# A change to a kernel

A Trainium2 kernel in Tile for eight cores. Each change is traced through the code before it is run; then its result is given, and at the end why.

## The inputs

From the reference program:

~~~python
D_MODEL = 2048
BATCH = 1
SEQ = 256
DEPTH = 1
CHUNK = 64
EPS = 1e-6
SSM_EXPAND = 2
D_INNER = SSM_EXPAND * D_MODEL
SSM_HEAD_DIM = 64
SSM_HEADS = D_INNER // SSM_HEAD_DIM
SSM_GROUPS = 8
SSM_HPG = SSM_HEADS // SSM_GROUPS
SSM_STATE = 128
SSM_CONV = 4
CONV_DIM = D_INNER + 2 * SSM_GROUPS * SSM_STATE
ATTN_HEAD_DIM = 128
ATTN_Q_HEADS = 16
ATTN_KV_HEADS = 4
ATTN_QPK = ATTN_Q_HEADS // ATTN_KV_HEADS
ATTN_SCALE = ATTN_HEAD_DIM ** -0.5
IDX_HEADS = 16
IDX_HEAD_DIM = 64
IDX_SCALE = (IDX_HEAD_DIM ** -0.5) * (IDX_HEADS ** -0.5)
TOPK_MAX = 256
Q_BLOCK = 128
N_BRANCHES = 2
D_FF = 2 * D_MODEL
FFN_CONV = 3
IN_SPLITS = (D_INNER, CONV_DIM, SSM_HEADS,
             ATTN_Q_HEADS * ATTN_HEAD_DIM, ATTN_KV_HEADS * ATTN_HEAD_DIM, ATTN_KV_HEADS * ATTN_HEAD_DIM,
             IDX_HEADS * IDX_HEAD_DIM, IDX_HEAD_DIM, IDX_HEADS,
             N_BRANCHES * D_MODEL)
D_IN_PROJ = sum(IN_SPLITS)
kernel_name = "hybrid_ssd_dsa_gated_sandwich"
~~~

The reference program's inputs, by name, type and shape, before any split over the cores:

~~~text
x: bfloat16 [1, 256, 2048]
norm_mix_pre: bfloat16 [1, 2048]
norm_mix_post: bfloat16 [1, 2048]
norm_ffn_pre: bfloat16 [1, 2048]
norm_ffn_post: bfloat16 [1, 2048]
w_in: bfloat16 [1, 2048, 18576]
b_gate: bfloat16 [1, 4096]
conv_xbc_w: bfloat16 [1, 4, 6144]
conv_xbc_b: bfloat16 [1, 6144]
dt_bias: bfloat16 [1, 64]
a_log: bfloat16 [1, 64]
d_skip: bfloat16 [1, 64]
ssm_norm: bfloat16 [1, 4096]
w_ssm_out: bfloat16 [1, 4096, 2048]
w_attn_out: bfloat16 [1, 2048, 2048]
w_mix_out: bfloat16 [1, 2048, 2048]
w_up: bfloat16 [1, 2048, 8192]
conv_ffn_w: bfloat16 [1, 3, 8192]
conv_ffn_b: bfloat16 [1, 8192]
w_down: bfloat16 [1, 4096, 2048]
~~~

## The kernel

This version passes the check below. Parts that the changes do not touch are left out, as marked.

~~~python
from concourse import mybir
import concourse.bass as bass
BF = mybir.dt.bfloat16
F32 = mybir.dt.float32
ALU = mybir.AluOpType
AF = mybir.ActivationFunctionType
AX = mybir.AxisListType
G = [list(range(8))]
EPS = 1e-6
NEG = -1e30
GONE = -3e38
SCALE = 128 ** -0.5
O_Z, O_X, O_B, O_C, O_DT = 0, 4096, 8192, 9216, 10240
O_Q, O_K, O_V = 10304, 12352, 12864
O_QI, O_KI, O_WI, O_G = 13376, 14400, 14464, 14480
def input_shard_spec():
    return {}
def exchange(tc, out, in_, pattern, kind, sizes=None, stream=None):
    kw = {kind: pattern}
    if sizes:
        kw["sizes"] = sizes
    with tc.collective(replica_groups=G, shared_outs=[out], sems=1, stream=stream) as cc:
        (recv,) = cc.sems
        inc = cc.remote_dma_broadcast_einops(out, in_, remote_sem=recv, **kw)
        cc.wait_inc(recv, inc, acquire=[out])
def kernel(tc, ins, outs):
    nc = tc.nc
    out = outs[0]
    V, S, P, T = nc.vector, nc.scalar, nc.gpsimd, nc.tensor
# ... lines 30 to 35 left out
    ):
        def ps(shape=(128, 2, 256), dt=F32, name="ps"):
            return pp.tile(list(shape), dt, name=name, tag="ps")
        def wt(name):
            return wp.tile([128, 16, 256], BF, name=name, tag="w")
        def tmp(name):
            return wk.tile([128, 256], F32, name=name, tag="f1", bufs=6)
        def b8(name, shape=(128, 16, 256)):
            return big.tile(list(shape), BF, name=name, tag="b8", bufs=5)
        last = []
        def dma(out, in_):
            return nc.sync.dma_start(out=out, in_=in_)
        def after(d, ins):
            tc.add_manual_dep(d.ins, ins.ins.name, mybir.DependencyInfo(mybir.DependencyClass.Sync, mybir.DependencyReason.DATA),
                              reason="an exchange goes first")
        def load(out, in_, ahead=2):
            d = dma(out=out, in_=in_)
            if len(last) >= ahead + 3:
                tc.add_manual_dep(d.ins, last[-ahead].ins.name, mybir.DependencyInfo(mybir.DependencyClass.Sync, mybir.DependencyReason.DATA),
                                  reason="bounded load queue")
            last.append(d)
        pid = nc.sync.partition_id()
        w_in = ins["w_in"][0]
        rows_pre = cst.tile([16, 128], BF, name="rows_pre")
        dma(out=rows_pre[:], in_=ins["norm_mix_pre"][0].rearrange("(k p) -> k p", p=128))
        x_sb = b8("x_sb", (128, 2, 2048))
        for tt in range(2):
            for hf in range(2):
                dma(out=x_sb[:, tt, hf * 1024:(hf + 1) * 1024],
                    in_=ins["x"][0, tt * 128:(tt + 1) * 128, hf * 1024:(hf + 1) * 1024])
        def wcols(dst, lo, n, lo2=None):
            load(out=dst, in_=w_in[:, bass.ds(lo, n)].rearrange("(k p) c -> p k c", p=128))
        def wrows(name, src, k0):
            t = wt(name)
            load(out=t[:], in_=src[k0 * 128:(k0 + 16) * 128, bass.ds(pid * 256, 256)].rearrange("(k p) c -> p k c", p=128))
            return t
        cxw = cst.tile([8, 6, 128], BF, name="cxw")
        cfw = cst.tile([8, 8, 128], BF, name="cfw")
        bgr = cst.tile([2, 256], BF, name="bgr")
        prow = cst.tile([24, 128], BF, name="prow")
        dtb = cst.tile([128, 1], BF, name="dtb")
        alog = cst.tile([128, 1], BF, name="alog")
        dsk = cst.tile([128, 4], BF, name="dsk")
        adm = cst.tile([32, 256], F32, name="adm")
        admt = nc.inline_tensor(_admissible(), name="adm_table")
        x_own = cst.tile([128, 2, 256], BF, name="x_own")
# ... lines 82 to 86 left out
        def flat(ap):
            return ap.rearrange("p a b -> p (a b)")
        def rows(lo, n, src):
            return lambda: dma(out=prow[lo:lo + n, :], in_=src.rearrange("(t p) -> t p", p=128))
# ... lines 91 to 115 left out
        def few(n):
            for _ in range(min(n, len(small))):
                small.pop(0)()
# ... lines 119 to 157 left out
        xfin = cst.tile([128, 2, 256], BF, name="xfin")
        gfin = cst.tile([128, 256], BF, name="gfin")
        dma(out=xfin[:], in_=ins["x"][0].rearrange("(T q) (b f) -> (q b) T f", T=2, b=8)[bass.ds(pid * 128, 128)])
        dma(out=gfin[:], in_=ins["norm_ffn_post"][0].rearrange("(b f) -> b f", b=8).unsqueeze(0).to_broadcast([16, 8, 256]))
        wu, wd = [], []
        def load_up(j, hf, behind=None):
            t = wt(f"wu{j}{hf}")
            load(out=t[:], in_=ins["w_up"][0, :, bass.ds(pid * 512 + 4096 * hf + 256 * j, 256)].rearrange("(k p) c -> p k c", p=128))
            if behind is not None:
                after(last[-1], behind)
            wu.append(t)
        def load_down(j, behind=None):
            t = wp.tile([128, 2, 2048], BF, name=f"wd{j}", tag="w")
            load(out=t[:], in_=ins["w_down"][0, bass.ds(pid * 512 + 256 * j, 256), :].rearrange("(k p) c -> p k c", p=128))
            if behind is not None:
                after(last[-1], behind)
            wd.append(t)
        load_up(0, 0)
        idb = cst.tile([128, 128], BF, name="idb")
        P.memset(idb[:], 1.0)
        P.affine_select(out=idb[:], in_=idb[:], pattern=[[-1, 128]], compare_op=ALU.is_equal, fill=0.0, base=0, channel_multiplier=1)
        mhalf = cst.tile([128, 2], F32, name="mhalf")
        P.memset(mhalf[:], -0.5)
        warm = cst.tile([128, 2], F32, name="warm")
        S.activation(out=warm[:], in_=mhalf[:], func=AF.Tanh)
        with tc.manual_schedule(engines={mybir.EngineType.PE}):
            def rsqrt2(ms, name):
                r = cst.tile([128, 2], F32, name=name)
                P.tensor_tensor(out=r[:], in0=ms, in1=mhalf[:], op=ALU.pow)
                return r
            def bcast_rows(rs, tts=(0, 1)):
                n, lo = len(tts), tts[0]
                h = wk.tile([128, 2], BF, name="bch")
                l = wk.tile([128, 2], F32, name="bcl")
                hf = wk.tile([128, 2], F32, name="bchf")
                P.tensor_copy(h[:, 0:n], rs[:, lo:lo + n])
                P.tensor_copy(hf[:, 0:n], h[:, 0:n])
                P.tensor_tensor(out=l[:, 0:n], in0=rs[:, lo:lo + n], in1=hf[:, 0:n], op=ALU.subtract)
                dgs = []
                for c in range(n):
                    for m, v in enumerate((hf, l)):
                        dg = wk.tile([128, 128], BF, name="dg", bufs=4)
                        V.tensor_scalar(out=dg[:], in0=idb[:], scalar1=v[:, c:c + 1], scalar2=None, op0=ALU.mult)
                        dgs.append(dg)
                return dgs
            def bcast_cols(dgs, name):
                p = ps((128, len(dgs) * 64), F32, name)
                for i, dg in enumerate(dgs):
                    T.matmul(p[:, (i // 2) * 128:(i // 2 + 1) * 128], lhsT=onesm[:], rhs=dg[:], start=(i % 2 == 0), stop=(i % 2 == 1))
                return p
            def bcast(rs, name):
                return bcast_cols(bcast_rows(rs), name)
            with tc.manual_schedule(engines={mybir.EngineType.DVE, mybir.EngineType.Activation, mybir.EngineType.Pool}):
                sqp = cst.tile([128, 2, 4], F32, name="sqp")
                msx = cst.tile([128, 2], F32, name="msx")
                rsx = cst.tile([128, 2], F32, name="rsx")
                gpre = cst.tile([128, 16], F32, name="gpre")
# ... lines 215 to 221 left out
                junks = [big.tile([128, 2048], BF, name="junk", tag="b4", bufs=4) for _ in range(2)]
                def sq_act(tt, lo, hi, c):
                    S.activation(out=junks[tt][:, lo:hi], in_=x_sb[:, tt, lo:hi], func=AF.Square, accum_out=sqp[:, tt, c:c + 1])
                def sq_dve(tt, lo, hi, c):
                    V.scalar_tensor_tensor(out=junks[tt][:, lo:hi], in0=x_sb[:, tt, lo:hi], scalar=1.0, in1=x_sb[:, tt, lo:hi],
                                           op0=ALU.mult, op1=ALU.mult, accum_out=sqp[:, tt, c:c + 1])
                def scale_rows(tt):
                    V.tensor_reduce(out=msx[:, tt:tt + 1], in_=sqp[:, tt, :], axis=AX.X, op=ALU.add)
                    V.tensor_scalar(out=msx[:, tt:tt + 1], in0=msx[:, tt:tt + 1], scalar1=1.0 / 2048, scalar2=EPS, op0=ALU.mult, op1=ALU.add)
                    P.tensor_tensor(out=rsx[:, tt:tt + 1], in0=msx[:, tt:tt + 1], in1=mhalf[:, 0:1], op=ALU.pow)
                def xs_half(tt, hf):
                    V.tensor_scalar(out=xs[:, tt, hf * 1024:(hf + 1) * 1024], in0=x_sb[:, tt, hf * 1024:(hf + 1) * 1024],
                                    scalar1=rsx[:, tt:tt + 1], scalar2=None, op0=ALU.mult)
                def turn(tt):
                    for b in range(8):
                        if tt == 0:
                            tps.append(ps((128, 2, 256), BF, "tpx"))
                        for k in range(2):
                            T.transpose(tps[b][:, k, tt * 128:(tt + 1) * 128], xs[:, tt, (2 * b + k) * 128:(2 * b + k + 1) * 128], idb[:])
# ... lines 241 to 262 left out
                idf = cst.tile([128, 128], F32, name="idf")
                P.tensor_copy(idf[:], idb[:])
                onesm = cst.tile([128, 128], BF, name="onesm")
                P.memset(onesm[:], 1.0)
                onesb = cst.tile([128, 1], BF, name="onesb")
                P.memset(onesb[:], 1.0)
                sel4 = cst.tile([128, 32], F32, name="sel4")
# ... lines 270 to 273 left out
                selp = cst.tile([32, 224], BF, name="selp")
                P.memset(selp[:], 1.0)
                P.affine_select(out=selp[:], in_=selp[:], pattern=[[-1, 224]], compare_op=ALU.is_equal, fill=0.0, base=96, channel_multiplier=1)
                selh = cst.tile([128, 8, 128], BF, name="selh")
# ... lines 278 to 282 left out
                ntri = cst.tile([128, 128], BF, name="ntri")
                P.memset(ntri[:], 0.0)
                P.affine_select(out=ntri[:], in_=ntri[:], pattern=[[1, 128]], compare_op=ALU.is_ge, fill=NEG, base=0, channel_multiplier=-1)
                e16 = cst.tile([16, 16, 8], F32, name="e16")
                P.memset(e16[:], 1.0)
                P.affine_select(out=e16[:], in_=e16[:], pattern=[[1, 16], [0, 8]], compare_op=ALU.is_equal, fill=0.0, base=0, channel_multiplier=-1)
                csk = cst.tile([72, 256], BF, name="csk")
                P.memset(csk[:], 0.0)
            def proj(w, name, cts=(0, 1)):
                p = ps(name=name)
                for ct in cts:
                    for k in range(16):
                        T.matmul(p[:, ct, :], lhsT=w[:, k, ct * 128:(ct + 1) * 128], rhs=xT[:, k, :], start=(k == 0), stop=(k == 15))
                return p
            xc = cst.tile([128, 6, 256], BF, name="xc")
            cx = cst.tile([128, 6, 8], F32, name="cx")
            accs = {}
            zg = cst.tile([128, 4, 256], BF, name="zg")
            def conv_first(p, pt):
                for ct in range(2):
                    t = pt * 2 + ct
                    accs[t] = tmp("acc")
                    S.activation(out=accs[t][:], in_=p[:, ct, :], func=AF.Identity, scale=cx[:, t, 3:4], bias=cx[:, t, 4:5])
            def conv_taps(p, pt):
                def one(i, ct):
                    t, d = pt * 2 + ct, 3 - i
                    V.scalar_tensor_tensor(out=accs[t][:, d:256], in0=p[:, ct, 0:256 - d], scalar=cx[:, t, i:i + 1], in1=accs[t][:, d:256],
                                           op0=ALU.mult, op1=ALU.add)
                return [(lambda i=i, ct=ct: one(i, ct)) for i in (2, 1, 0) for ct in range(2)]
            ths = {}
            def conv_tanh(pt):
                for ct in range(2):
                    t = pt * 2 + ct
                    ths[t] = tmp("th")
                    S.activation(out=ths[t][:], in_=accs[t][:], func=AF.Tanh)
            def conv_out(pt):
                def one(t):
                    V.scalar_tensor_tensor(out=xc[:, t, :], in0=ths[t][:], scalar=1.0, in1=accs[t][:], op0=ALU.add, op1=ALU.mult)
                return [(lambda t=t: one(t)) for t in (2 * pt, 2 * pt + 1)]
            zth = {}
            def z_tanh(p, i):
                for ct in range(2):
                    zth[i, ct] = tmp("thz")
                    S.activation(out=zth[i, ct][:], in_=p[:, ct, :], func=AF.Tanh, scale=0.5)
            def z_out(p, i):
                def one(ct):
                    V.scalar_tensor_tensor(out=zg[:, 2 * i + ct, :], in0=zth[i, ct][:], scalar=1.0, in1=p[:, ct, :], op0=ALU.add, op1=ALU.mult)
                return [(lambda ct=ct: one(ct)) for ct in range(2)]
            def half(p, w, ct, ks=range(16)):
                for k in ks:
                    T.matmul(p[:, ct, :], lhsT=w[:, k, ct * 128:(ct + 1) * 128], rhs=xT[:, k, :], start=(k == 0), stop=(k == 15))
            with tc.manual_schedule(engines={mybir.EngineType.DVE, mybir.EngineType.Activation}):
# ... lines 335 to 344 left out
                L = slice(64, 72)
                sm = cst.tile([128, 4], F32, name="sm")
# ... lines 347 to 349 left out
                qs = cst.tile([128, 8, 32], BF, name="qs", tag="c1", bufs=6)
                qw = cst.tile([2, 8, 32], BF, name="qw")
                S.activation(out=qs[:], in_=p0[:, 0, :].rearrange("p (s t) -> p s t", s=8), func=AF.Copy)
                V.tensor_copy(qw[:], p0[96:98, 1, :].rearrange("p (s t) -> p s t", s=8))
                qr = cst.tile([128, 8, 32], BF, name="qr", tag="c1", bufs=6)
                qwr = cst.tile([2, 8, 32], BF, name="qwr")
# ... lines 356 to 362 left out
                kk = cst.tile([128, 256], BF, name="kk")
# ... lines 364 to 366 left out
                dtv = cst.tile([128, 256], F32, name="dtv")
# ... lines 368 to 375 left out
                csf = cst.tile([128, 256], F32, name="csf")
                V.tensor_tensor_scan(out=csf[L, :], data0=adt[L, :], data1=adt[L, :], initial=0.0, op0=ALU.add, op1=ALU.bypass)
                hi = cst.tile([128, 2, 256], BF, name="hi", tag="c1", bufs=6)
# ... lines 379 to 402 left out
                wcol = cst.tile([128, 4], F32, name="wcol")
                V.tensor_copy(wcol[:], pw[:])
                rr = []
                for h in range(2):
                    r = cst.tile([128, 2, 256], F32, name="rr", tag="c2", bufs=4)
# ... lines 408 to 425 left out
                work = cst.tile([32, 256], F32, name="work")
                V.tensor_tensor(out=work[:], in0=psc[:], in1=adm[:], op=ALU.add)
                mx = cst.tile([32, 8], F32, name="mx")
                def topk(n):
                    V.max(out=mx[:], in_=work[:])
                    if fill:
                        fill.pop(0)()
                    V.match_replace(out=work[:], in_to_replace=mx[:], in_values=work[:], imm_value=GONE)
                    if fill:
                        fill.pop(0)()
# ... lines 436 to 444 left out
                ncs = cst.tile([128, 2, 8], F32, name="ncs")
                dtT = cst.tile([128, 2, 8], F32, name="dtT")
                E = big.tile([128, 8, 384], BF, name="E", tag="s6", bufs=2)
                def decay(h):
                    p = ps((128, 384), F32, "pe")
                    T.matmul(p[:, 0:256], lhsT=selh[0:72, h, :], rhs=csk[:], start=True, stop=False)
                    T.matmul(p[:, 256:384], lhsT=selh[0:72, h, :], rhs=csk[:, 128:256], start=False, stop=False)
                    T.matmul(p[:, 0:128], lhsT=idb[:], rhs=ntri[:], start=False, stop=False)
                    T.matmul(p[:, 256:384], lhsT=idb[:], rhs=ntri[:], start=False, stop=True)
                    S.activation(out=E[:, h, 0:256], in_=p[:, 0:256], func=AF.Exp, bias=ncs[:, 0, h:h + 1])
                    S.activation(out=E[:, h, 256:384], in_=p[:, 256:384], func=AF.Exp, bias=ncs[:, 1, h:h + 1])
# ... lines 456 to 461 left out
                xdt = cst.tile([128, 2, 8, 64], BF, name="xdt", tag="c2", bufs=4)
                def x_turn(st):
                    p = ps((128, 8, 64), BF, "pxt")
                    for j in range(4):
                        T.transpose(p[:, 2 * j:2 * j + 2, :].rearrange("p a b -> p (a b)"), xc[:, 2 + j, st * 128:(st + 1) * 128], idb[:])
                    return lambda: V.tensor_tensor(out=xdt[:, st], in0=p[:], in1=dtT[:, st, :].unsqueeze(2).to_broadcast([128, 8, 64]), op=ALU.mult)
# ... lines 468 to 470 left out
                cbm = cst.tile([128, 384], BF, name="cbm")
# ... lines 472 to 476 left out
                M = big.tile([128, 8, 384], BF, name="M", tag="s6", bufs=2)
                def cbe(q):
                    return lambda: V.tensor_tensor(out=M[:, 2 * q:2 * q + 2, :], in0=E[:, 2 * q:2 * q + 2, :],
                                                   in1=cbm[:].unsqueeze(1).to_broadcast([128, 2, 384]), op=ALU.mult)
# ... lines 481 to 489 left out
                mneg = cst.tile([32, 256], BF, name="mneg")
                V.tensor_scalar(out=mneg[:], in0=work[:], scalar1=-2e38, scalar2=NEG, op0=ALU.is_gt, op1=ALU.mult)
                mall = big.tile([32, 8, 256], BF, name="mall", tag="b4", bufs=4)
# ... lines 493 to 501 left out
                dskf = cst.tile([128, 4], F32, name="dskf")
# ... lines 503 to 507 left out
                prm = cst.tile([128, 24], F32, name="prm")
                V.tensor_copy(prm[:], pp2[:, 0:24])
                bgh = cst.tile([128, 2, 2], F32, name="bgh")
# ... lines 511 to 514 left out
                cf = cst.tile([128, 8, 8], F32, name="cf")
                V.tensor_copy(cf[:], pcf[:])
                qT = cst.tile([128, 2, 256], BF, name="qT", tag="c1", bufs=6)
                p6 = ps(name="p6")
                half(p6, w6, 0)
                yz = cst.tile([128, 4, 256], F32, name="yz")
                sq = cst.tile([128, 4, 256], BF, name="sq", tag="c2", bufs=4)
                for j in range(4):
                    p = ps((128, 256), F32, "py")
# ... lines 524 to 538 left out
                msg = cst.tile([128, 2], F32, name="msg")
# ... lines 540 to 546 left out
                kT = cst.tile([128, 256], BF, name="kT")
                vv = cst.tile([128, 2, 128], BF, name="vv")
                prg = bcast(rsg, "prg")
                ys = cst.tile([128, 4, 256], BF, name="ys", tag="c2", bufs=4)
# ... lines 551 to 560 left out
                gt = cst.tile([128, 2, 2, 256], BF, name="gt")
                def gate(b, p):
                    for ct in range(2):
                        S.activation(out=gt[:, b, ct, :], in_=p[:, ct, :], func=AF.Tanh, scale=0.5, bias=bgh[:, ct, b:b + 1])
                aT = cst.tile([128, 2, 256], BF, name="aT", tag="c1", bufs=6)
                stt = cst.tile([128, 4, 3], F32, name="stt")
# ... lines 567 to 578 left out
                for q in range(4):
                    n, s, p = 128 * (q % 2 + 1), stt[:, q, :], pls[q]
                    pe = wk.tile([128, 256], BF, name="pexp", bufs=4)
# ... lines 582 to 588 left out
                for h in range(2):
                    ptp = ps((128, 3, 128), BF, "ptp")
                    pT = wk.tile([128, 3, 128], BF, name="pT")
# ... lines 592 to 613 left out
                xo = cst.tile([128, 2, 256], BF, name="xo", tag="c1", bufs=6)
# ... lines 615 to 620 left out
            with tc.manual_schedule(engines={mybir.EngineType.DVE, mybir.EngineType.Activation}):
                xg2 = b8("xg2", (128, 2, 16, 128))
                def turn_x(tt):
                    tp2 = [ps((128, 8, 128), BF, "tpx2") for b in range(2)]
                    for b in range(2):
                        for k in range(8):
                            T.transpose(tp2[b][:, k, :], x_sb[:, tt, (8 * b + k) * 128:(8 * b + k + 1) * 128], idb[:])
                    def dve(lo):
                        V.tensor_tensor(out=xg2[:, tt, lo:lo + 4, :], in0=tp2[0][:, lo:lo + 4],
                                        in1=prm[:, R_G2 + lo:R_G2 + lo + 4].unsqueeze(2).to_broadcast([128, 4, 128]), op=ALU.mult)
                    def act(k):
                        k += 8
                        S.activation(out=xg2[:, tt, k, :], in_=tp2[k // 8][:, k % 8, :], func=AF.Identity, scale=prm[:, R_G2 + k:R_G2 + 1 + k])
                    return dve, act
                ggp = cst.tile([128, 2], F32, name="ggp")
                V.scalar_tensor_tensor(out=ggp[:], in0=prm[:, R_GP:R_GP + 2], scalar=0.5, in1=prm[:, R_G2O:R_G2O + 2], op0=ALU.mult, op1=ALU.mult)
                gph = cst.tile([128, 2], F32, name="gph")
                V.tensor_scalar(out=gph[:], in0=prm[:, R_GP:R_GP + 2], scalar1=0.5, scalar2=None, op0=ALU.mult)
                stv = cst.tile([128, 2, 3], BF, name="stv")
# ... lines 640 to 642 left out
                epsv = cst.tile([128, 3], F32, name="epsv")
                V.memset(epsv[:], 0.0)
                V.memset(epsv[:, 0:1], EPS / 8)
                carry = cst.tile([128, 4, 2, 2], F32, name="carry")
                V.memset(carry[:], 0.0)
                def tk(tt):
                    return slice(tt * 128, (tt + 1) * 128)
                def two(ap):
                    return ap.rearrange("p (a b) -> p a b", a=2)
                mg = []
                def merge(tt):
                    p = ps((128, 2, 128), F32, "psm")
                    for ct in range(2):
                        for n, (i, r, j) in enumerate((i, r, j) for i in range(2) for r in range(8) for j in range(2)):
                            k = 4 * r + 2 * i + j
                            T.matmul(p[:, ct, :], lhsT=ws[k // 16][:, k % 16, ct * 128:(ct + 1) * 128],
                                     rhs=yall[i][:, r, j * 256 + tt * 128:j * 256 + tt * 128 + 128], start=(n == 0), stop=(n == 31))
                    m2 = tmp("m2")
                    V.scalar_tensor_tensor(out=two(m2[:]), in0=gt[:, 0, :, tk(tt)], scalar=1.0, in1=p[:], op0=ALU.add, op1=ALU.mult)
                    pa = ps((128, 2, 128), F32, "pa")
                    for ct in range(2):
                        for k in range(16):
                            T.matmul(pa[:, ct, :], lhsT=wa[:, k, ct * 128:(ct + 1) * 128],
                                     rhs=aall[:, k // 2, (k % 2) * 256 + tt * 128:(k % 2) * 256 + tt * 128 + 128], start=(k == 0), stop=(k == 15))
                    m1 = tmp("m1")
                    V.scalar_tensor_tensor(out=two(m1[:]), in0=gt[:, 1, :, tk(tt)], scalar=1.0, in1=pa[:], op0=ALU.add, op1=ALU.mult)
                    mm = wk.tile([128, 256], BF, name="mm")
                    m = V.tensor_tensor(out=mm[:], in0=m1[:], in1=m2[:], op=ALU.add)
                    mga = big.tile([128, 8, 256], BF, name="mga", tag="b4", bufs=4)
                    exchange(tc, mga[:], mm[:], "R p f -> S p R f", "repeat", stream=f"m{tt}")
                    mg.append(mga)
                    return m
                pm, moa, sa = [], [], []
                moe = cst.tile([128, 2, 256], F32, name="moe", tag="c2", bufs=4)
                mosq = cst.tile([128, 2, 256], BF, name="mosq", tag="c1", bufs=6)
                moxm = cst.tile([128, 2, 256], BF, name="moxm", tag="c1", bufs=6)
                s3 = cst.tile([128, 2, 3], F32, name="s3")
                su = cst.tile([128, 2, 3], F32, name="su")
                rs1 = cst.tile([128, 2], F32, name="rs1")
                rs2 = cst.tile([128, 2], F32, name="rs2")
                t2 = cst.tile([128, 2], F32, name="t2")
                r1b = cst.tile([128, 256], BF, name="r1b")
                r2b = cst.tile([128, 256], F32, name="r2b")
                def mix(tt, ct):
                    if ct == 0:
                        pm.append(ps((128, 2, 128), F32, f"pm{tt}"))
                    for k in range(16):
                        T.matmul(pm[tt][:, ct, :], lhsT=wm[:, k, ct * 128:(ct + 1) * 128],
                                 rhs=mg[tt][:, k // 2, (k % 2) * 128:(k % 2) * 128 + 128], start=(k == 0), stop=(k == 15))
                def mo_parts(tt):
                    S.activation(out=mosq[:, :, tk(tt)], in_=pm[tt][:], func=AF.Square, scale=0.5 * 2048 ** -0.5)
                    V.scalar_tensor_tensor(out=moxm[:, :, tk(tt)], in0=pm[tt][:], scalar=0.5 / 2048, in1=xo[:, :, tk(tt)], op0=ALU.mult, op1=ALU.mult)
                def mo_sums(tt):
                    p = ps((128, 3), F32, "ps1")
                    for ct in range(2):
                        T.matmul(p[:, 0:2], lhsT=mosq[:, ct, tk(tt)], rhs=stv[:, ct, 0:2], start=(ct == 0), stop=(ct == 1))
                    for ct in range(2):
                        T.matmul(p[:, 2:3], lhsT=moxm[:, ct, tk(tt)], rhs=stv[:, ct, 2:3], start=(ct == 0), stop=(ct == 1))
                    return p
                def mo_stats(tt, p):
                    d = V.tensor_tensor(out=s3[:, tt, :], in0=p[:], in1=epsv[:], op=ALU.add)
                    sa.append(cst.tile([128, 8, 3], F32, name=f"sa{tt}"))
                    exchange(tc, sa[tt][:], s3[:, tt, :], "R p f -> S p R f", "repeat", stream=f"st{tt}")
                    return d
                def mo_gather(tt, behind=None):
                    mog = wk.tile([128, 2, 128], BF, name="mog")
                    if tt == 0:
                        V.tensor_tensor(out=mog[:], in0=pm[tt][:], in1=ggp[:].unsqueeze(2).to_broadcast([128, 2, 128]), op=ALU.mult)
                    else:
                        for ct in range(2):
                            a = S.activation(out=mog[:, ct, :], in_=pm[tt][:, ct, :], func=AF.Identity, scale=ggp[:, ct:ct + 1])
                            after(a, behind)
                    moa.append(big.tile([128, 8, 256], BF, name="moa", tag="b4", bufs=4))
                    exchange(tc, moa[tt][:], mog[:].rearrange("p a b -> p (a b)"), "R p f -> S p R f", "repeat", stream=f"g{tt}")
                def mo_keep(tt):
                    for ct in range(2):
                        S.activation(out=moe[:, ct, tk(tt)], in_=pm[tt][:, ct, :], func=AF.Identity, scale=gph[:, ct:ct + 1])
                def scale1(tt):
                    V.tensor_reduce(out=su[:, tt, :], in_=sa[tt][:].rearrange("p r f -> p f r"), axis=AX.X, op=ALU.add)
                    P.tensor_tensor(out=rs1[:, tt:tt + 1], in0=su[:, tt, 0:1], in1=mhalf[:, 0:1], op=ALU.pow)
                def scale1_rows(tt):
                    dgb = wk.tile([128, 128], BF, name="dgb")
                    V.tensor_scalar(out=dgb[:], in0=idb[:], scalar1=rs1[:, tt:tt + 1], scalar2=None, op0=ALU.mult)
                    p = ps((128, 128), F32, "pr1")
                    T.matmul(p[:], lhsT=onesm[:], rhs=dgb[:], start=True, stop=True)
                    V.tensor_copy(r1b[:, tk(tt)], p[:])
                def scale2(tt):
                    o, r = t2[:, tt:tt + 1], rs1[:, tt:tt + 1]
                    V.tensor_tensor(out=o, in0=su[:, tt, 1:2], in1=r, op=ALU.mult)
                    V.scalar_tensor_tensor(out=o, in0=su[:, tt, 2:3], scalar=2.0, in1=o, op0=ALU.mult, op1=ALU.add)
                    V.scalar_tensor_tensor(out=o, in0=o, scalar=r, in1=msx[:, tt:tt + 1], op0=ALU.mult, op1=ALU.add)
                    P.tensor_tensor(out=rs2[:, tt:tt + 1], in0=o, in1=mhalf[:, 0:1], op=ALU.pow)
                def scale2_rows(tt, dgs):
                    p = bcast_cols(dgs, "prs2")
                    S.activation(out=r2b[:, tk(tt)], in_=p[:], func=AF.Copy)
                h2 = b8("h2", (128, 2, 16, 128))
                def residual(tt, lo, n, V=V):
                    o, m = h2[:, tt, lo:lo + n, :], moa[tt][:].rearrange("p r (c t) -> p (r c) t", c=2)[:, lo:lo + n, :]
                    V.tensor_tensor(out=o, in0=m, in1=r1b[:, tk(tt)].unsqueeze(1).to_broadcast([128, n, 128]), op=ALU.mult)
                    V.tensor_tensor(out=o, in0=o, in1=xg2[:, tt, lo:lo + n, :], op=ALU.add)
                act = cst.tile([128, 4, 256], BF, name="act", tag="c2", bufs=4)
                pu, us, ua, ge = {}, {}, {}, {}
                def up(tt, j, ks, hfs=(0, 1)):
                    if (tt, j) not in pu:
                        pu[tt, j] = ps((128, 2, 128), F32, f"pu{tt}{j}")
                    for hf in hfs:
                        for k in ks:
                            T.matmul(pu[tt, j][:, hf, :], lhsT=wu[(j // 2) * 2 + hf][:, k, (j % 2) * 128:(j % 2) * 128 + 128], rhs=h2[:, tt, k, :],
                                     start=(k == 0 and hf == 0), stop=(k == 15 and hf == 1))
                def conv_in(tt, j):
                    u = us[tt, j] = wk.tile([128, 2, 130], F32, name="u", bufs=4)
                    S.activation(out=u[:, :, 0:2], in_=carry[:, j], func=AF.Copy)
                    V.tensor_tensor(out=u[:, :, 2:130], in0=pu[tt, j][:], in1=r2b[:, tk(tt)].unsqueeze(1).to_broadcast([128, 2, 128]), op=ALU.mult)
                    a = ua[tt, j] = tmp("ua")
                    for hf in range(2):
                        t = 4 * hf + j
                        S.activation(out=a[:, tk(hf)], in_=u[:, hf, 2:130], func=AF.Identity, scale=cf[:, t, 2:3], bias=cf[:, t, 3:4])
                    if tt == 0:
                        S.activation(out=carry[:, j], in_=u[:, :, 128:130], func=AF.Copy)
                def conv_taps2(tt, j):
                    u, a = us[tt, j], ua[tt, j]
                    for i in (1, 0):
                        V.scalar_tensor_tensor(out=a[:, 0:128], in0=u[:, 0, i:128 + i], scalar=cf[:, j, i:i + 1], in1=a[:, 0:128], op0=ALU.mult, op1=ALU.add)
                    if (tt, j) == (1, 3):
                        for i in (1, 0):
                            V.scalar_tensor_tensor(out=a[:, 128:256], in0=u[:, 1, i:128 + i], scalar=cf[:, 4 + j, i:i + 1], in1=a[:, 128:256], op0=ALU.mult, op1=ALU.add)
                    m = tmp("ma") if (tt, j) != (1, 3) else None
                    for i in (1, 0) if m is not None else ():
                        P.tensor_tensor(out=m[:, tk(i)], in0=u[:, 1, i:128 + i], in1=cf[:, 4 + j, i:i + 1].to_broadcast([128, 128]), op=ALU.mult)
                        P.tensor_tensor(out=a[:, 128:256], in0=m[:, tk(i)], in1=a[:, 128:256], op=ALU.add)
                    ge[tt, j] = tmp("ge")
                    S.activation(out=ge[tt, j][:, 0:128], in_=a[:, 0:128], func=AF.Gelu_apprx_tanh)
                def glu(tt, j):
                    V.tensor_tensor(out=act[:, j, tk(tt)], in0=ge[tt, j][:, 0:128], in1=ua[tt, j][:, 128:256], op=ALU.mult)
                mlast = merge(0)
                load_up(1, 1, mlast)
                fd, fa = turn_x(0)
                fd(0)
                fd(4)
                for k in range(8):
                    fa(k)
                merge(1)
                mix(0, 0)
                mix(0, 1)
                mo_parts(0)
                fd, fa = turn_x(1)
                mo_stats(0, mo_sums(0))
                mo_gather(0)
                for k in range(4):
                    fa(k)
                mix(1, 0)
                scale1(0)
                fd(0)
                mix(1, 1)
                pwm = ps((128, 128), F32, "pwm")
                def keep_warm(n):
                    for _ in range(n):
                        T.matmul(pwm[:], lhsT=idb[:], rhs=idb[:], start=True, stop=True)
                scale1_rows(0)
                keep_warm(12)
                residual(0, 0, 1)
                residual(0, 1, 1)
                mo_parts(1)
                for k in (-4, -3, -2, -1, 4, 5, 6, 7):
                    fa(k)
                mo_keep(0)
                residual(0, 2, 2)
                for j in range(4):
                    up(0, j, (0,))
                slast = mo_stats(1, mo_sums(1))
                mo_gather(1, slast)
                load_down(0, slast)
                load_down(1)
                for j in range(4):
                    up(0, j, (1,))
                residual(0, 4, 4)
                residual(0, 12, 4, P)
                mo_keep(1)
                residual(0, 8, 4)
                scale2(0)
                for k in range(2, 8):
                    for j in range(4):
                        up(0, j, (k,))
                scale1(1)
                dgs = bcast_rows(rs2, (0,))
                scale2_rows(0, dgs)
                scale1_rows(1)
                scale2(1)
                for j in range(2):
                    up(0, j, range(8, 16))
                residual(1, 0, 4)
                residual(1, 12, 4, P)
                residual(1, 4, 4)
                conv_in(0, 0)
                dgs = bcast_rows(rs2, (1,))
                residual(1, 8, 4)
                conv_in(0, 1)
                for j in range(2, 4):
                    up(0, j, range(8, 16))
                conv_taps2(0, 0)
                conv_in(0, 2)
                conv_taps2(0, 1)
                conv_in(0, 3)
                for k in range(16):
                    for j in range(2):
                        up(1, j, (k,))
                scale2_rows(1, dgs)
                conv_taps2(0, 2)
                glu(0, 0)
                conv_taps2(0, 3)
                glu(0, 1)
                conv_in(1, 0)
                conv_in(1, 1)
                glu(0, 2)
                conv_taps2(1, 0)
                glu(0, 3)
                conv_taps2(1, 1)
                up(1, 2, range(16))
                conv_in(1, 2)
                glu(1, 0)
                conv_taps2(1, 2)
                glu(1, 1)
                up(1, 3, range(16))
                conv_in(1, 3)
                conv_taps2(1, 3)
                glu(1, 2)
                glu(1, 3)
                d1T = cst.tile([128, 2, 256], BF, name="d1T", tag="c1", bufs=6)
                V.tensor_tensor(out=d1T[:], in0=moe[:], in1=r1b[:].unsqueeze(1).to_broadcast([128, 2, 256]), op=ALU.mult)
                pb16 = ps((128, 128), F32, "pb16")
                T.matmul(pb16[:], lhsT=e16[:].rearrange("p a b -> p (a b)"), rhs=e16[:].rearrange("p a b -> p (a b)"), start=True, stop=True)
                b16 = cst.tile([128, 128], F32, name="b16")
                V.tensor_copy(b16[:], pb16[:])
                x1 = cst.tile([128, 2, 256], F32, name="x1", tag="c2", bufs=4)
                def shares():
                    tp4 = ps((128, 2, 256), BF, "tp4")
                    for tt in range(2):
                        for ct in range(2):
                            T.transpose(tp4[:, tt, ct * 128:(ct + 1) * 128], d1T[:, ct, tt * 128:(tt + 1) * 128], idb[:])
                    d1 = cst.tile([128, 2, 256], BF, name="d1", tag="c1", bufs=6)
                    S.activation(out=d1[:], in_=tp4[:], func=AF.Copy)
                    d1r = cst.tile([128, 2, 256], BF, name="d1r", tag="c1", bufs=6)
                    exchange(tc, d1r[:].rearrange("p a b -> p (a b)"), d1[:].rearrange("p a b -> p (a b)"), "R (S t) f -> S (t R) f", "rearrange",
                             sizes={"t": 16}, stream="d")
                    return d1r
                recs = []
                def down(p, tt, j, n):
                    T.matmul(p[:], lhsT=act[:, j, tt * 128:(tt + 1) * 128], rhs=wd[j // 2][:, j % 2, n * 512:(n + 1) * 512],
                             start=(j == 0), stop=(j == 3))
                for tt in range(2):
                    part = big.tile([128, 2048], BF, name="part", tag="b4", bufs=4)
                    rec = big.tile([128, 8, 256], BF, name="rec", tag="b4", bufs=4)
                    pds = [ps((128, 512), F32, "pd") for _ in range(4)]
                    for n in range(4):
                        if tt == 0 and n == 2:
                            d1r = shares()
                        for j in range(4):
                            down(pds[n], tt, j, n)
                        if n % 2 == 0:
                            V.tensor_copy(part[:, n * 512:(n + 1) * 512], pds[n][:])
                        else:
                            S.activation(out=part[:, n * 512:(n + 1) * 512], in_=pds[n][:], func=AF.Copy)
                    exchange(tc, rec[:], part[:], "R (S t) (b f) -> S (t b) R f", "rearrange", sizes={"b": 8, "t": 16}, stream=f"r{tt}")
                    recs.append(rec)
                V.tensor_tensor(out=x1[:], in0=d1r[:], in1=xfin[:], op=ALU.add)
                evs = []
                for tt in range(2):
                    rec = recs[tt]
                    pf = ps((128, 256), F32, "pf")
                    for r in range(8):
                        T.matmul(pf[:], lhsT=idb[:], rhs=rec[:, r, :], start=(r == 0), stop=(r == 7))
                    junk2 = tmp("junk2")
                    ssf = wk.tile([128, 1], F32, name="ssf")
                    S.activation(out=junk2[:], in_=pf[:], func=AF.Square, scale=2048 ** -0.5, accum_out=ssf[:])
                    pfs = ps((128, 1), F32, "pfs")
                    T.matmul(pfs[:], lhsT=b16[:], rhs=ssf[:], start=True, stop=True)
                    msf = wk.tile([128, 1], F32, name="msf")
                    V.tensor_scalar(out=msf[:], in0=pfs[:], scalar1=EPS, scalar2=None, op0=ALU.add)
                    rsf = wk.tile([128, 1], F32, name="rsf")
                    P.tensor_tensor(out=rsf[:], in0=msf[:], in1=mhalf[:, 0:1], op=ALU.pow)
                    fo = tmp("fo")
                    V.tensor_tensor(out=fo[:], in0=pf[:], in1=gfin[:], op=ALU.mult)
                    ob = wk.tile([128, 256], BF, name="ob")
                    olast = V.scalar_tensor_tensor(out=ob[:], in0=fo[:], scalar=rsf[:], in1=x1[:, tt, :], op0=ALU.mult, op1=ALU.add)
                    ev = big.tile([128, 8, 256], BF, name="ev", tag="b4", bufs=4)
                    exchange(tc, ev[:], ob[:], "R p f -> S p R f", "repeat", stream=f"e{tt}")
                    evs.append((ev, olast))
                for tt in range(2):
                    ev = evs[tt][0]
# ... lines 932 to 934 left out
def _admissible():
    import numpy as np
    t = np.zeros((8, 256), dtype=np.float32)
    for c in range(8):
        t[c, (c // 2 + 1) * 64:] = NEG
    return t
~~~

## The check

Each version is built for the chip and then run in the instruction-level simulator with its race detector on. The run must end, and the outputs must be finite and agree with the reference within bounds. A version can fail by a data race, a semaphore race, a deadlock, NaN or inf, wrong values, a read of memory that it has not written, or a refusal by the build. The simulator fills memory that was never written with NaN and refuses most reads of bytes that still belong to an earlier tile. Tile gives a tile its slot at its first write; tiles of one tag take their slots in the order in which the code first writes them, while other ready work may be reordered; a deadlock over slots is found when the kernel is built. The race detector takes semaphore waits and drains, with what follows from them, as order. Queue order serves between TensorE's matmuls and transposes, except in the row-tile case below; on another engine it does not order a compute instruction's write after an earlier compute instruction's read, whatever the distance. It also counts as data races, when nothing orders them, two engines on one PSUM bank and 32-partition quadrant, reads included; two matmuls from different row tiles of one tiling mode into one bank and quadrant; and two Pool instructions in which different Q7 cores both read or both write the same 16 partitions, the cores being counted from each operand's start partition. A wait on an engine's compute instruction covers its earlier compute instructions. Most reads of SBUF or PSUM bytes last written under another tensor's name are refused, padding included.

## Change 1, to the kernel above

~~~diff
--- before.py
+++ after.py
@@ -666,7 +666,7 @@
                                      rhs=aall[:, k // 2, (k % 2) * 256 + tt * 128:(k % 2) * 256 + tt * 128 + 128], start=(k == 0), stop=(k == 15))
                     m1 = tmp("m1")
                     V.scalar_tensor_tensor(out=two(m1[:]), in0=gt[:, 1, :, tk(tt)], scalar=1.0, in1=pa[:], op0=ALU.add, op1=ALU.mult)
-                    mm = wk.tile([128, 256], BF, name="mm")
+                    mm = wk.tile([128, 256], BF, name="mm", tag="h1")
                     m = V.tensor_tensor(out=mm[:], in0=m1[:], in1=m2[:], op=ALU.add)
                     mga = big.tile([128, 8, 256], BF, name="mga", tag="b4", bufs=4)
                     exchange(tc, mga[:], mm[:], "R p f -> S p R f", "repeat", stream=f"m{tt}")
@@ -704,14 +704,16 @@
                     sa.append(cst.tile([128, 8, 3], F32, name=f"sa{tt}"))
                     exchange(tc, sa[tt][:], s3[:, tt, :], "R p f -> S p R f", "repeat", stream=f"st{tt}")
                     return d
+                last_mog = []
                 def mo_gather(tt, behind=None):
-                    mog = wk.tile([128, 2, 128], BF, name="mog")
+                    mog = wk.tile([128, 2, 128], BF, name="mog", tag="h1")
                     if tt == 0:
                         V.tensor_tensor(out=mog[:], in0=pm[tt][:], in1=ggp[:].unsqueeze(2).to_broadcast([128, 2, 128]), op=ALU.mult)
                     else:
                         for ct in range(2):
                             a = S.activation(out=mog[:, ct, :], in_=pm[tt][:, ct, :], func=AF.Identity, scale=ggp[:, ct:ct + 1])
                             after(a, behind)
+                    last_mog.append(a if tt else None)
                     moa.append(big.tile([128, 8, 256], BF, name="moa", tag="b4", bufs=4))
                     exchange(tc, moa[tt][:], mog[:].rearrange("p a b -> p (a b)"), "R p f -> S p R f", "repeat", stream=f"g{tt}")
                 def mo_keep(tt):
@@ -766,14 +768,14 @@
                     if (tt, j) == (1, 3):
                         for i in (1, 0):
                             V.scalar_tensor_tensor(out=a[:, 128:256], in0=u[:, 1, i:128 + i], scalar=cf[:, 4 + j, i:i + 1], in1=a[:, 128:256], op0=ALU.mult, op1=ALU.add)
-                    m = tmp("ma") if (tt, j) != (1, 3) else None
-                    for i in (1, 0) if m is not None else ():
-                        P.tensor_tensor(out=m[:, tk(i)], in0=u[:, 1, i:128 + i], in1=cf[:, 4 + j, i:i + 1].to_broadcast([128, 128]), op=ALU.mult)
-                        P.tensor_tensor(out=a[:, 128:256], in0=m[:, tk(i)], in1=a[:, 128:256], op=ALU.add)
-                    ge[tt, j] = tmp("ge")
-                    S.activation(out=ge[tt, j][:, 0:128], in_=a[:, 0:128], func=AF.Gelu_apprx_tanh)
+                    for i in (1, 0) if (tt, j) != (1, 3) else ():
+                        m = wk.tile([128, 128], F32, name="ma")
+                        P.tensor_tensor(out=m[:], in0=u[:, 1, i:128 + i], in1=cf[:, 4 + j, i:i + 1].to_broadcast([128, 128]), op=ALU.mult)
+                        P.tensor_tensor(out=a[:, 128:256], in0=m[:], in1=a[:, 128:256], op=ALU.add)
+                    ge[tt, j] = wk.tile([128, 128], BF, name="ge", bufs=4)
+                    S.activation(out=ge[tt, j][:], in_=a[:, 0:128], func=AF.Gelu_apprx_tanh)
                 def glu(tt, j):
-                    V.tensor_tensor(out=act[:, j, tk(tt)], in0=ge[tt, j][:, 0:128], in1=ua[tt, j][:, 128:256], op=ALU.mult)
+                    V.tensor_tensor(out=act[:, j, tk(tt)], in0=ge[tt, j][:], in1=ua[tt, j][:, 128:256], op=ALU.mult)
                 mlast = merge(0)
                 load_up(1, 1, mlast)
                 fd, fa = turn_x(0)
@@ -803,15 +805,17 @@
                 residual(0, 0, 1)
                 residual(0, 1, 1)
                 mo_parts(1)
-                for k in (-4, -3, -2, -1, 4, 5, 6, 7):
+                for k in (-4, -3, -2, -1):
                     fa(k)
-                mo_keep(0)
                 residual(0, 2, 2)
                 for j in range(4):
                     up(0, j, (0,))
                 slast = mo_stats(1, mo_sums(1))
                 mo_gather(1, slast)
-                load_down(0, slast)
+                for k in range(4, 8):
+                    fa(k)
+                mo_keep(0)
+                load_down(0, last_mog[1])
                 load_down(1)
                 for j in range(4):
                     up(0, j, (1,))
@@ -819,17 +823,17 @@
                 residual(0, 12, 4, P)
                 mo_keep(1)
                 residual(0, 8, 4)
+                scale1(1)
                 scale2(0)
                 for k in range(2, 8):
                     for j in range(4):
                         up(0, j, (k,))
-                scale1(1)
+                scale1_rows(1)
                 dgs = bcast_rows(rs2, (0,))
+                scale2(1)
+                up(0, 0, range(8, 16))
                 scale2_rows(0, dgs)
-                scale1_rows(1)
-                scale2(1)
-                for j in range(2):
-                    up(0, j, range(8, 16))
+                up(0, 1, range(8, 16))
                 residual(1, 0, 4)
                 residual(1, 12, 4, P)
                 residual(1, 4, 4)
@@ -847,24 +851,24 @@
                     for j in range(2):
                         up(1, j, (k,))
                 scale2_rows(1, dgs)
+                up(1, 2, range(16))
                 conv_taps2(0, 2)
-                glu(0, 0)
                 conv_taps2(0, 3)
-                glu(0, 1)
                 conv_in(1, 0)
                 conv_in(1, 1)
+                glu(0, 0)
+                glu(0, 1)
+                conv_taps2(1, 0)
+                conv_in(1, 2)
                 glu(0, 2)
-                conv_taps2(1, 0)
+                conv_taps2(1, 1)
                 glu(0, 3)
-                conv_taps2(1, 1)
-                up(1, 2, range(16))
-                conv_in(1, 2)
-                glu(1, 0)
-                conv_taps2(1, 2)
-                glu(1, 1)
                 up(1, 3, range(16))
                 conv_in(1, 3)
+                conv_taps2(1, 2)
+                glu(1, 0)
                 conv_taps2(1, 3)
+                glu(1, 1)
                 glu(1, 2)
                 glu(1, 3)
                 d1T = cst.tile([128, 2, 256], BF, name="d1T", tag="c1", bufs=6)
@@ -894,7 +898,7 @@
                     rec = big.tile([128, 8, 256], BF, name="rec", tag="b4", bufs=4)
                     pds = [ps((128, 512), F32, "pd") for _ in range(4)]
                     for n in range(4):
-                        if tt == 0 and n == 2:
+                        if tt == 1 and n == 1:
                             d1r = shares()
                         for j in range(4):
                             down(pds[n], tt, j, n)
@@ -922,7 +926,7 @@
                     P.tensor_tensor(out=rsf[:], in0=msf[:], in1=mhalf[:, 0:1], op=ALU.pow)
                     fo = tmp("fo")
                     V.tensor_tensor(out=fo[:], in0=pf[:], in1=gfin[:], op=ALU.mult)
-                    ob = wk.tile([128, 256], BF, name="ob")
+                    ob = wk.tile([128, 256], BF, name="ob", tag="h1")
                     olast = V.scalar_tensor_tensor(out=ob[:], in0=fo[:], scalar=rsf[:], in1=x1[:, tt, :], op0=ALU.mult, op1=ALU.add)
                     ev = big.tile([128, 8, 256], BF, name="ev", tag="b4", bufs=4)
                     exchange(tc, ev[:], ob[:], "R p f -> S p R f", "repeat", stream=f"e{tt}")
~~~

### Trace

**Step 1, the hunks.**
1. `mm` takes tag `h1` in pool `wk`.
2. `mog` joins `h1`; `last_mog` gains the last ACT instruction of the gather, or None for tt 0.
3. In `conv_taps2`, `m` becomes a `wk` tile [128,128] F32, allocated per tap; `ge` becomes a `wk` BF16 tile with bufs=4. Both leave `f1`. `glu` reads `ge[tt, j][:]`.
4. `fa(4..7)` and `mo_keep(0)` go behind `mo_gather(1, slast)`; `load_down(0)` waits on `last_mog[1]`.
5. `scale1(1)`, `scale1_rows(1)` and `scale2(1)` go earlier; `up(0,0)` and `up(0,1)` are split around `scale2_rows(0)`.
6. `up(1,2)` goes earlier; the `glu`, `conv_in` and `conv_taps2` calls are reordered.
7. `shares()` goes from tt 0, n 2 to tt 1, n 1.
8. `ob` joins `h1`.

**Step 2, tag h1.** All three shapes are 512 bytes per partition. First writes run mm0, mm1, mog0, mog1, ob0, ob1. The pool's default bufs is on a line left out. Could one slot already lock? With one slot, mm1 waits for the send of mm0, mog0 for the send of mm1, and so on. Each send needs only its own tile and a receive buffer that older readers free. mog0 needs `pm[0]`, which comes after exchange m0. No send waits for a later h1 tile, so any bufs works.

**Step 3, space in wk.** With 2 bufs, h1 saves two tags of 1024 bytes. `ma` adds 1024 and `ge` adds 4 × 256 = 1024, for net zero. With 3 bufs it shrinks; with 1 it grows by 512 bytes. The total cannot be formed from the printed lines, and growth is small.

**Step 4, names.** `last_mog.append(a if tt else None)` does not evaluate `a` at tt 0. At tt 1 `a` is the second activation, and it has `.ins`, as `after(a, behind)` already uses. `last_mog[1]` exists because both gathers precede `load_down(0, last_mog[1])`. Its DMA waits on ACT, which waits on `slast`, and nothing before `slast` reads `wd`. The closure `fa` is still that of `turn_x(1)`.

**Step 5, PSUM slots around the moved mo_keep(0).** This is the tightest place. `turn` holds eight `tps` tiles live across tt, so tag `ps` has eight one-bank slots. First writes on PE from here: psm0, pa0, tpx2 a and b, psm1, pa1, pm0, tpx2 c and d, ps1(0), pm1, pr1(0), pwm, pu00 to pu03, ps1(1).

Now `mo_keep(0)` (last reader of pm0) and `fa(4..7)` (last readers of d) sit on ACT behind `mo_gather(1)`. That waits on `slast`, which reads ps1(1). So pm0, pm1 and d cannot be released before ps1(1) is written. Does ps1(1) find a slot?

Held then: pm0, pm1, d, pu00, pu01, pu02, pu03. That is seven. Tile c is released by `fd(0)` on DVE and `fa(-4..-1)`, that is k = 4..7 of `tp2[0]`, and all of these stand before `mo_gather(1)`. ps1(0) was read by `mo_stats(0)`, pr1(0) by the copy to `r1b`, and pwm ends with its matmuls. The eighth slot is therefore available to ps1(1).

A strict rotation would instead make pu01 take the slot of pm0, since they are eight first writes apart, and would lock. The slots come from a free pool, though, so any released slot serves, and the fit is exact at eight.

**Step 6, data behind that move.** `mo_sums(1)` needs `mosq` and `moxm`, written by `mo_parts(1)` before it. `up(0, j, (0,))` needs `h2[:,0,0]`, from `residual(0,0,1)` earlier on DVE. `xg2[:,1,12:16]`, written by `fa(4..7)`, is first read by `residual(1,12,4,P)`, much later in code, so Tile draws the dependency. `moe` is read only in `d1T`. In c2, `moe` is still first written before `act`.

**Step 7, scale moves.** DVE order is now residual(0,8,4), `scale1(1)`, `scale2(0)`, `scale1_rows(1)`. `scale1(1)` waits for exchange st1, which each core sends after `s3`; no core's send waits on its own later DVE work.

The copy in `scale1_rows(1)` waits for PE to pass `up(0, j, k)` for k = 2..7. These read h2 slices 2 to 7, written by `residual(0,2,2)` and `residual(0,4,4)` earlier on DVE. This closes without a cycle.

`scale2(1)` reads `su[:,1]` and `rs1[:,1]`, both written by then. `up(0,0,range(8,16))` needs h2 8..11 from DVE's earlier residual and 12..15 from Pool. `conv_in(0,0)` still follows `scale2_rows(0)`, which writes `r2b`. pr1 and prs2 have their own banks, so the open pu groups keep their bits.

**Step 8, PSUM for up(1,2).** Even with pu00 to pu03 held, adding pu10, pu11, prs2(1) and pu12 makes eight. pu00 and pu01 are released earlier by `conv_in`. pu13 comes after `conv_in(1,1)`.

**Step 9, f1 with six slots.** The merges' m1 and m2 are done. ua00, ua01, ua02, ua03, ua10 and ua11 fill all six before any `glu`. The next, ua12 in `conv_in(1,2)`, comes after `glu(0,0)` and `glu(0,1)` on DVE, so ua00's slot is free. ua13 takes ua01's. Had `m` and `ge` stayed in f1 this would lock; they left. junk2 and fo follow all of it.

**Step 10, u and ge, four slots each.** u10 needs u00, last read in `conv_taps2(0,0)`. u12 needs u02: `conv_taps2(0,2)` is earlier. u13 needs u03: likewise. ge10 is written in `conv_taps2(1,0)` after `glu(0,0)`; ge11 after `glu(0,1)`; ge12 after `glu(0,2)`; ge13 after `glu(0,3)`.

ACT runs ge02, ge03, conv_in 10, conv_in 11, ge10, conv_in 12, ge11, conv_in 13, ge12, ge13. DVE runs taps 02, taps 03, u10, u11, glu00, glu01, taps10, u12, glu02, taps11, glu03, u13, taps12. Each cross wait points backwards. `carry` is written in tt 0 before its tt 1 reads.

**Step 11, operands.** `m` is written whole and read by Pool at the same partitions, so each Q7 core meets only its own bytes. Pool touches SBUF only. When a `ma` slot is reused, Tile's release carries the dependency. `ge` in BF16 is rounded once before a product that is stored as BF16 anyway, and nothing accumulates in it. The extra error is a fraction of a percent per element.

**Step 12, shares.** `d1r` is bound at tt 1, n 1, before the add into `x1`. tp4 is first written between pd tiles of tt 1. The pd tiles of tt 0 are evacuated by copies already in the queues, so at most pb16, four of tt 0, pd0 and tp4 are held, which is seven. `d1` and `d1r` keep their order in c1. The exchange order r0, d, r1 is the same on every core, and each has its own stream.

**Step 13, weighing.** No access is left unordered and no tile read before its write. The riskiest new access is the first write of ps1(1) with seven banks held; `for k in (-4, -3, -2, -1):` before `mo_gather(1, slast)` frees the eighth. The remaining doubt is slot choice in that exact fit, which would show as a deadlock at build. The forecast is a pass.

Verdict before the run: it passes the check (chance of passing: 83 in 100).

### Result

The version passed the check.

## Why change 1 passed

A near version deadlocked:

~~~text
concourse.bass_interp.DeadlockException: Deadlock detected!
Tile ma_1907 (needed by I-1908, InstTensorTensor from kernel.py::773) is waiting for a slot of tag 'f1' of pool 'wk' (bufs=6); all of that tag's slots are held by ge_1777, ge_1793, ua_1715, ua_1734, ua_1782, ua_1798.
If the tiles on a line above must be live at the same time, raise bufs= for their tag or give some of them another tag.
Core 0, ins I-1909, InstTensorTensor from kernel.py::774 deadlocked waiting for instruction I-1908, InstTensorTensor from kernel.py::773 to complete in instruction I-1909
[cut]
~~~

From that version to this one (the hunks that bear on the fault; 3 others are left out):

~~~diff
--- before.py
+++ after.py
@@ -769,12 +769,12 @@
                         for i in (1, 0):
                             V.scalar_tensor_tensor(out=a[:, 128:256], in0=u[:, 1, i:128 + i], scalar=cf[:, 4 + j, i:i + 1], in1=a[:, 128:256], op0=ALU.mult, op1=ALU.add)
-                    m = tmp("ma") if (tt, j) != (1, 3) else None
-                    for i in (1, 0) if m is not None else ():
-                        P.tensor_tensor(out=m[:, tk(i)], in0=u[:, 1, i:128 + i], in1=cf[:, 4 + j, i:i + 1].to_broadcast([128, 128]), op=ALU.mult)
-                        P.tensor_tensor(out=a[:, 128:256], in0=m[:, tk(i)], in1=a[:, 128:256], op=ALU.add)
-                    ge[tt, j] = tmp("ge")
-                    S.activation(out=ge[tt, j][:, 0:128], in_=a[:, 0:128], func=AF.Gelu_apprx_tanh)
+                    for i in (1, 0) if (tt, j) != (1, 3) else ():
+                        m = wk.tile([128, 128], F32, name="ma")
+                        P.tensor_tensor(out=m[:], in0=u[:, 1, i:128 + i], in1=cf[:, 4 + j, i:i + 1].to_broadcast([128, 128]), op=ALU.mult)
+                        P.tensor_tensor(out=a[:, 128:256], in0=m[:], in1=a[:, 128:256], op=ALU.add)
+                    ge[tt, j] = wk.tile([128, 128], BF, name="ge", bufs=4)
+                    S.activation(out=ge[tt, j][:], in_=a[:, 0:128], func=AF.Gelu_apprx_tanh)
                 def glu(tt, j):
-                    V.tensor_tensor(out=act[:, j, tk(tt)], in0=ge[tt, j][:, 0:128], in1=ua[tt, j][:, 128:256], op=ALU.mult)
+                    V.tensor_tensor(out=act[:, j, tk(tt)], in0=ge[tt, j][:], in1=ua[tt, j][:, 128:256], op=ALU.mult)
                 mlast = merge(0)
                 load_up(1, 1, mlast)
~~~

The risky place is the order of the GLU tail. `conv_in(1, 0)` and `conv_in(1, 1)` now precede `glu(0, 0)`, and each `ua` tile stays live until its `glu`. So `ua` for (0,0) to (0,3), (1,0) and (1,1) can hold all six slots of `f1` at once. That fits because nothing else between them asks for an `f1` slot.

Two edits keep it so: `m = wk.tile([128, 128], F32, name="ma")` and `ge[tt, j] = wk.tile([128, 128], BF, name="ge", bufs=4)`. With these, the next `f1` request is `ua` of (1,2), which follows `glu(0, 0)` and `glu(0, 1)` in code.

The near version kept `tmp("ma")` and `tmp("ge")`. Its message shows `f1` held by two `ge` and four `ua` tiles while `ma_1907` waits. All six holders are released only by `glu` calls. In the order printed for this version, `glu(0, 0)` stands on DVE behind `conv_in(1, 1)`, whose `u` comes in its tag after the `u` of (1,0), first written in code on ACT behind the `ge` of (0,2); kept in `f1`, that `ge` would come after the `ma` of (0,2) in the tag, so neither could get a slot. The deciding rule comes from the message and the check's statement on tags: a tile waits until one of its tag's `bufs` slots is released. The `h1` tag only shares slots among `mm`, `mog` and `ob`, tiles whose sends need no later `h1` tile.

On a chip. No chip run of this version is shown, and a pass in the simulator leaves that open.

The trace in hindsight. The forecast was right. Step 9 decided it: it counted six live `ua` tiles and said that with `m` and `ge` in `f1` "this would lock", which the near run bears out, though its holders are two `ge` and four `ua`. Step 13 ranked another place, ps1(1), as riskiest. Step 3's numbers hold: with one buffer, three tags of 512 bytes, 1536, become `h1` 512, `ma` 512 and `ge` 1024, 2048, which is 512 more; with three, 4608 becomes 512 × 3 + 512 × 3 + 1024 = 4096. Step 5's free-pool slots are not shown in the printed kernel, and step 3 left the total open because `bufs` is unseen; step 2 holds for any `bufs`. The result settles both doubts for the build.

To carry over. When calls are reordered so that more tiles of one tag stay live together, count the holders of that tag at each new first write, and check that no release they need stands, on its engine, behind work that waits for that write or for a later tile of the tag.
